# A change to a kernel

A Trainium2 kernel in raw Bass. Each change is traced through the code before it is run; then its result is given, and at the end why.

## The inputs

From the reference program:

~~~python
D_MODEL = 1024
BATCH = 1
SEQ = 256
DEPTH = 1
N_MEM = 256
D_MIX = D_MODEL
DN_HEADS = 4
DN_HEAD_DIM = 128
DN_WIDTH = DN_HEADS * DN_HEAD_DIM
CONV_WIDTH = 4
CHUNK = 64
S5_WIDTH = D_MIX - DN_WIDTH
S5_CH_PER_GROUP = 16
S5_GROUPS = S5_WIDTH // S5_CH_PER_GROUP
S5_STATE = 64
X_HEADS = 4
X_HEAD_DIM = D_MODEL // X_HEADS
D_FF = -(-8 * D_MODEL // (3 * 256)) * 256
EPS = 1e-6
OFF_Q = 0
OFF_K = OFF_Q + DN_WIDTH
OFF_V = OFF_K + DN_WIDTH
OFF_Z = OFF_V + DN_WIDTH
OFF_A = OFF_Z + DN_WIDTH
OFF_B = OFF_A + DN_HEADS
OFF_U = OFF_B + DN_HEADS
D_IN = OFF_U + S5_WIDTH
DEPTH_2 = 2
HEAD_DIM = 64
N_HEADS = D_MODEL // HEAD_DIM
N_SB_HEADS = N_HEADS // 2
N_MOBA_HEADS = N_HEADS - N_SB_HEADS
N_FOX_HEADS = N_HEADS
Q_BLOCK = 128
MOBA_BLOCK = 256
MOBA_TOPK = 3
ROPE_THETA = 10000.0
MEM_LEN = 256
XA_HEADS = 4
XA_HEAD_DIM = 64
XA_DIM = XA_HEADS * XA_HEAD_DIM
D_FF_2 = 2816
CONV_WIDTH_2 = 3
RMS_EPS = 1e-6
NEG_INF = -1e9
N_EVEN = (DEPTH_2 + 1) // 2
N_ODD = DEPTH_2 // 2
def setup_inputs(seed=0):
    out = dict(first_inputs(seed))
    for name, value in second_inputs(seed + 1).items():
        if name != "x":
            out[name + "_2"] = value
    return out
def setup_inputs(seed=0):
    import zlib
    import numpy as np
    out = dict(_drawn_inputs(seed))
    spreads = {}
    factors = {'norm_mix_g': 3.097,
     'dn_norm_g': 4.849,
     's5_a_re': 8.0,
     's5_a_im': 3.014,
     's5_b_re': 4.348,
     's5_b_im': 4.272,
     's5_c_re': 4.276,
     's5_c_im': 4.274,
     's5_log_dt': 3.15,
     's5_b_glu': 8.0,
     'norm_x_g': 8.0,
     'norm_mem_g': 8.0,
     'norm_ffn_g': 3.123,
     'norm_mix_g_2': 3.486,
     'norm_xa_g_2': 8.0,
     'norm_mem_g_2': 8.0,
     'norm_ffn_g_2': 2.951,
     'ffn_conv_b_2': 2.914,
     'final_norm_g_2': 2.791}
    for name, (base, spread) in spreads.items():
        noise = np.random.default_rng([zlib.crc32(name.encode()), seed]).standard_normal(out[name].shape)
        drawn = base * np.exp(spread * noise) if base else spread * noise
        out[name] = __import__('jax').numpy.asarray(drawn.astype(out[name].dtype))
    for name, factor in factors.items():
        out[name] = (out[name] * factor).astype(out[name].dtype)
    return out
~~~

## The kernel

This version passes the check below. Parts that the changes do not touch are left out, as marked.

~~~python
import itertools
from contextlib import ExitStack
import numpy as np
import concourse.bass as bass
from concourse import mybir
P = 128
T = 256
D = 1024
KD = D // P
TT = T // P
F32, F32R, BF16, I32 = mybir.dt.float32, mybir.dt.float32r, mybir.dt.bfloat16, mybir.dt.int32
ACT = mybir.ActivationFunctionType
# ... lines 13 to 15 left out
NF = 22
# ... lines 17 to 49 left out
SLOT = {x: s for s, x in enumerate(in_turn())}
ROW_OF = [ROW[name] + j for name, j in SLOT]
FIRST = {name: SLOT[name, 0] for name in ROW}
SHAPE = {name: (k, m) for name, _, k, m in LINEARS}
KIND = {name: kind for name, kind, _, _ in LINEARS}
STEPS = [(name, j) for name in ("w_in", "m_k1", "m_v1", "m_k0", "m_v0", "x_v", "x_k")
         for j in range(SHAPE[name][0] * SHAPE[name][1] // 8)]
ARG_AT = {4 + 3 * n: n for n in range(8)}
IN_AT = {5 + 3 * n: n for n in range(8)}
# ... lines 59 to 76 stand in the diff
ROPE_Q_AT = {2 * p + 1: p for p in range(4, 8)}
ROPE_K_AT = {2 * p + 2: p for p in range(4, 8)}
# ... lines 79 to 145 left out
    def inc(self, label, *events, by=1):
        sem = self.sem(label)
        self.counts[label] += by
        for e in events:
            assert e not in self.events, e
            self.events[e] = (label, self.counts[label])
        return sem, by
    def at(self, event):
        if self.known is None:
            return self.sem("first_pass"), 1
        label, value = self.known[event]
        return self.sem(label), value
# ... lines 158 to 168 left out
def build(nc, io, known):
    with ExitStack() as ctx:
        sig = Signals(nc, ctx, known)
        inc, at, last = sig.inc, sig.at, sig.last
# ... lines 173 to 188 left out
        R, MR1, MR2 = (sb(n, [P, T])[:] for n in ("rstd", "mem_rstd1", "mem_rstd2"))
        RC = sb("rstd_cols", [P, 3, TT])
        SQ = sb("squares", [P, 2, T])
        SMALL = sb("small", [P, 512])
        ONES_D = sb("ones_d", [P, P])
        MEM_SQ = sb("mem_squares", [P, 2, T])
# ... lines 195 to 197 left out
        bank = [PS[:, i, :] for i in range(8)]
# ... lines 199 to 207 left out
        def par(name, i=0, rows=slice(0, P), n=1):
            return PARS[rows, PAR[name] + i:PAR[name] + i + n]
# ... lines 210 to 214 left out
        eps_c, one_c, half_pi_c = con("eps", 1), con("one", 1), con("half_pi", 1)
# ... lines 216 to 236 left out
        CAX = area(8192, 16, 32)
# ... lines 238 to 241 left out
        ABBT = V1F[:, 0:1024].rearrange("p (a b c) -> p a b c", a=2, b=4)
        CARE, NCARE = (V1F[:, 1024 + 512 * i:1536 + 512 * i].rearrange("p (a b) -> p a b", a=16) for i in range(2))
        NCAIM = area(15360, 16, 32)
        LAG0 = area(15872, 4, 32)
# ... lines 246 to 249 left out
        BBT = area(17920, 2, 4, P)
# ... lines 251 to 264 left out
        GATE = sb("gates", [P, 2, T])
# ... lines 266 to 318 left out
        def _(pe):
# ... lines 320 to 408 left out
            def s5_turn():
# ... lines 410 to 416 left out
                ins.then_inc(*inc("s5_pe", "s5_turned"))
            def s5_lag0():
                pe.wait_ge(*at("s5_cneg"))
                for c, to in ((0, CRE), (1, CIM)):
                    for t in range(16):
                        q = 32 * (t % 4)
                        ins = mm(bank[5][q:q + 32, 32 * (t // 4):32 * (t // 4) + 32], BB[c][:, t, :], to[:, t, :],
                                 start=c == 0 and t < 4, stop=c == 1, tile_position=(0, q), skip_group_check=True)
                ins.then_inc(*inc("s5_pe", "s5_lag0_ps"))
            def s5_in(n):
                if n:
                    pe.wait_ge(*at(("s5_v", n - 1)))
                pe.wait_ge(*at("s5_bbt"))
                pe.wait_ge(*at(("u", n // 2)))
                for c in range(2):
                    for half, w in enumerate((ABBT, BBT)):
# ... lines 433 to 437 left out
                ins.then_inc(*inc("s5_pe", ("s5_bu", n)))
            def s5_out(g):
# ... lines 440 to 446 stand in the diff
                for t, q, _, _ in tiles:
                    mm(even[q:q + 32, :], LAG0[q:q + 32, g, :], U[q:q + 32, g, 0:P], start=True, stop=False,
                       tile_position=(q, q), skip_group_check=True)
                for i, (c, ca) in enumerate(((CRE, CARE), (NCRE, NCARE), (CIM, NCAIM), (CIM, NCAIM))):
# ... lines 451 to 504 left out
            def delta_y(l):
                pe.wait_ge(*at(("bk", min(l, 4))))
                if l:
                    pe.wait_ge(*at(("x", l)))
                b = take(("y", l))
                for n in range(8):
                    if l < 5:
                        for q, r in enumerate(BAND):
                            ins = mm(b[r, 32 * n:32 * n + 32], DTC[l % 3][r, n, :],
                                     XC[r, n, :] if l else con("ident32", 32, rows=r), start=True, stop=True,
                                     tile_position=(32 * q, 32 * q), skip_group_check=True)
                    elif l == 5:
                        for q in (0, 2):
                            ins = mm(b[BAND[q + 1], 32 * n:32 * n + 32], LT[BAND[q], n, 32 * q + 32:32 * q + 64],
                                     XC[BAND[q], n, :], start=True, stop=True, tile_position=(32 * q, 32 * q + 32),
                                     skip_group_check=True)
                    else:
                        ins = mm(b[64:128, 64 * n:64 * n + 64], LT[0:64, n, 64:128], X64[0:64, n, :], start=True,
                                 stop=True, tile_position=(0, 64), skip_group_check=True)
                ins.then_inc(*inc("delta_pe", ("y", l)))
# ... lines 525 to 583 left out
            def delta_on(i):
                pe.wait_ge(*at(("o_sq", i)))
                b = take(("on", i))
                mm(b[:, 0:T], con("ones_h", P), SQ[:, i % 2, :], start=True, stop=True).then_inc(
                    *inc("delta_pe", ("on", i)))
            def delta_vt():
                for half in range(2):
                    b = take(("vt", half))
# ... lines 592 to 594 left out
                    ins.then_inc(*inc("delta_pe", ("vt", half)))
                b = take("kt")
                for h in range(4):
                    ins = tp(b[:, h * P:(h + 1) * P], QKV[:, 4 + h, 0:P], ident)
                ins.then_inc(*inc("delta_pe", "kt"))
            for s, (name, j) in enumerate(STEPS):
# ... lines 601 to 607 stand in the diff
                                 stop=True, skip_group_check=True)
                    ins.then_inc(*inc("sums_done", ("sum", "mem2", KD - 1), ("sum", "mem1", KD - 1)))
                if s in OUT_AT:
                    s5_out(OUT_AT[s])
                middle = None
# ... lines 613 to 618 stand in the diff
                if s == KS_AT:
                    delta_ks()
                if s == VN1_AT:
                    delta_vn(1)
                if s == O1_AT:
                    delta_o1()
                for i in ON_AT.get(s, ()):
                    delta_on(i)
                if KIND[name] == "fm":
                    fm(name, j, x, lambda k: ("whole", ready, k), ahead_of={4: middle} if middle else ())
# ... lines 629 to 637 left out
                if s == 4:
                    s5_lag0()
                if s - 1 in L2_AT:
                    delta_l2(L2_AT[s - 1])
                if s == GATES_AT:
                    delta_gates()
                if s == BETA_AT:
# ... lines 645 to 662 stand in the diff
                    if name in ("m_o0", "m_o1") and m >= 2:
                        mean_square("f1" if name == "m_o0" else "f2", m - 2)
            residual("w_out", B, lambda k: ("mix_lo", "mix", k))
            HALF = (slice(0, 64), slice(64, 128))
# ... lines 667 to 929 left out
        def _(act):
            do = nc.scalar.activation
            done = [FIRST["x_v"]]
            def ahead(s):
                while done[0] <= min(s + SPLIT_SLOTS - 1, SLOTS - 1):
                    n = done[0]
                    act.wait_ge(*at(("w_raw", n)))
                    if not whole(n - SPLIT_SLOTS):
                        act.wait_ge(*at(("slot", n - SPLIT_SLOTS)))
                    do(WHI[:, n % SPLIT_SLOTS, :], RAW[:, n % RAW_SLOTS, :], ACT.Copy).then_inc(
                        *inc("w_hi_made", ("w_hi", n)))
                    done[0] += 1
# ... lines 942 to 945 left out
            def square(tag, m, src, ready, scale=1.0):
# ... lines 947 to 951 left out
                do(dst, src, ACT.Square, scale=scale).then_inc(*inc("squares", ("sq", tag, m)))
            def hi(tag, m, x, src, ready, after=None, key="a_hi"):
# ... lines 954 to 956 left out
                do(x[0][:, m, :], src, ACT.Copy).then_inc(*inc("input_hi", (key, tag, m)))
            def hi_gained(tag, m, x, src, g, ready):
                act.wait_ge(*at(ready))
                do(x[0][:, m, :], src, ACT.Copy, scale=par(g, m)).then_inc(*inc("input_hi", ("a_hi", tag, m)))
            def rstd(tag, dst, src=None, scale=1.0, rows=slice(0, P)):
                act.wait_ge(*at(("sum", tag, KD - 1)))
                do(dst, bank[2][:, 0:T] if src is None else src, ACT.Ln, bias=eps_c).then_inc(*inc("rstd", ("r_ln", tag)))
                act.wait_ge(*at(("r_ln", tag)))
                do(dst, dst, ACT.Exp, scale=-0.5).then_inc(*inc("rstd", ("r", tag)))
# ... lines 966 to 968 left out
            def s5_trig():
                act.wait_ge(*at("s5_turns"))
                do(SMALL[:, 96:112], SMALL[:, 80:96], ACT.Abs).then_inc(*inc("s5_act", "s5_abs"))
# ... lines 972 to 974 left out
                do(SMALL[:, 128:144], SMALL[:, 96:112], ACT.Sin, scale=-SIN_2PI, bias=par("half_pi")).then_inc(
# ... lines 976 to 978 left out
            do(SMALL[:, 0:16], par("log_dt", n=16), ACT.Exp).then_inc(*inc("s5_act", "s5_dt"))
            do(SMALL[0:4, 504:505], par("a_log", rows=slice(0, 4)), ACT.Exp).then_inc(*inc("s5_act", "exp_a_log"))
# ... lines 981 to 987 left out
            silu_set()
            act.wait_ge(*at("c_re"))
# ... lines 990 to 995 stand in the diff
            def s5_tables(n):
                er_, ei_ = TABLES[n % 2]
# ... lines 998 to 1000 left out
                do(ei_, TR, ACT.Sin, scale=SIN_2PI).then_inc(*inc("s5_act", ("s5_ei", n)))
                do(er_, TR, ACT.Abs).then_inc(*inc("s5_act", ("s5_eabs", n)))
                act.wait_ge(*at(("s5_eabs", n)))
                do(er_, er_, ACT.Sin, scale=-SIN_2PI, bias=half_pi_c).then_inc(*inc("s5_act", ("s5_e", n)))
            def conv_first(c):
                act.wait_ge(*at(("xs", c)))
                do(QKV[:, c, :], XS[:, c % 2, :], ACT.Copy, scale=par("conv_w", 36 + c)).then_inc(
# ... lines 1008 to 1011 left out
            def tok_out(name, nh, dst, i, tts=range(TT)):
                w = min(SHAPE[name][1], 4) * P
                for tt in tts:
                    act.wait_ge(*at((name, nh, tt)))
                    do(dst[:, tt, nh * w:(nh + 1) * w], acc((name, nh, tt))[:, 0:w], ACT.Copy,
                       scale=RC[:, i, tt:tt + 1]).then_inc(
                        *inc("tok_out", (name, "out", nh, tt), ("acc", (name, nh, tt))))
            turn = delta_banks(bank)
            def delta_l2_squares(i):
# ... lines 1021 to 1024 left out
                do(XS, QKV[:, 2 * i:2 * i + 2, :], ACT.Square).then_inc(*inc("delta_act", ("qk_sq", i)))
            def delta_l2_norm(i):
# ... lines 1027 to 1029 left out
                do(RN, turn[("l2", i)][0].rearrange("p (a b) -> p a b", a=2), ACT.Ln, bias=eps_c, scale=-1.0).then_inc(
                    *inc("delta_act", ("free", ("l2", i))))
                act.wait_ge(*last("delta_act"))
# ... lines 1033 to 1044 stand in the diff
                    act.wait_ge(*at(("dt_arg", half)))
                    do(DT[:, 4 * half:4 * half + 4, :], DT[:, 4 * half:4 * half + 4, :], ACT.Exp).then_inc(
                        *inc("delta_act", ("dt_exp", half)))
                    b = turn[("gb", half)][0].rearrange("p (a b) -> p a b", a=2)
                    do(E1[:, 2 * half:2 * half + 2, :], b[:, :, P:T], ACT.Exp).then_inc(
                        *inc("delta_act", ("free", ("gb", half))))
                act.wait_ge(*at("col_args"))
                do(SMALL[:, 436:444], SMALL[:, 436:444], ACT.Exp).then_inc(*inc("delta_act", "col_exps"))
            def delta_ys(l):
# ... lines 1054 to 1059 left out
                ins.then_inc(*inc("delta_act", ("ys", l), ("free", ("y", l))))
            def delta_s1():
                act.wait_ge(*at("s1"))
                do(S1, turn["s1"][0].rearrange("p (a b) -> p a b", a=4), ACT.Copy).then_inc(
                    *inc("delta_act", "s1s", ("free", "s1")))
            def delta_ot(c):
# ... lines 1066 to 1068 left out
                do(OT[:, :, c * P:(c + 1) * P], turn[("o", c)][0].rearrange("p (a b) -> p a b", a=4),
                   ACT.Copy).then_inc(*inc("delta_act", ("ot", c), ("free", ("o", c))))
            def delta_o_sq(i):
                if i >= 2:
                    act.wait_ge(*at(("on", i - 2)))
                act.wait_ge(*at(("ot", 1)))
                do(SQ[:, i % 2, :], OT[:, i, :], ACT.Square).then_inc(*inc("delta_act", ("o_sq", i)))
            def delta_on(i):
                act.wait_ge(*at(("on", i)))
                if i >= 2:
                    act.wait_ge(*at(("o_n", i - 2)))
                do(ORN[:, i % 2, :], turn[("on", i)][0][:, 0:T], ACT.Ln, bias=eps_c).then_inc(
                    *inc("delta_act", ("free", ("on", i))))
                act.wait_ge(*last("delta_act"))
                do(ORN[:, i % 2, :], ORN[:, i % 2, :], ACT.Exp, scale=-0.5).then_inc(*inc("delta_act", ("orn", i)))
            def delta_rhs():
                for half in range(2):
                    b = turn[("vt", half)][0]
                    act.wait_ge(*at(("vt", half)))
                    act.wait_ge(*at("cols_out"))
                    for i in range(4):
                        h, c = 2 * half + i // 2, i % 2
                        ins = do(RHS[:, 2 * h + c, :], b[:, i * P:(i + 1) * P], ACT.Copy,
                                 scale=SMALL[:, 420 + 8 * c + 4 + h:420 + 8 * c + 5 + h])
                    ins.then_inc(*inc("delta_act", ("rhs", half), ("free", ("vt", half))))
                act.wait_ge(*at("kt"))
                for h in range(4):
                    ins = do(KDEC[:, h, :], turn["kt"][0][:, h * P:(h + 1) * P], ACT.Copy,
                             scale=SMALL[:, 436 + h:437 + h])
                ins.then_inc(*inc("delta_act", "kdec", ("free", "kt")))
            def gained(tag, m, dst, src, g):
                act.wait_ge(*at(tag[0:4]))
                do(dst[:, m, :], src[:, m, :], ACT.Copy, scale=par(g, m)).then_inc(
                    *inc("mem_gained", ("whole", tag, m)))
            for s, (name, j) in enumerate(STEPS):
                if s in LEVEL_AT:
                    delta_ys(LEVEL_AT[s])
                if s == KS_AT:
                    delta_ot(0)
                if s == O1_AT:
                    delta_ot(1)
                    for i in range(2):
                        delta_o_sq(i)
                    ln_exp()
# ... lines 1113 to 1121 stand in the diff
                if 5 <= s < 17:
                    conv_first(s - 5)
                if 7 <= s < 19:
# ... lines 1125 to 1130 stand in the diff
                    m = MEM_SUMS_AT[s]
                    square("mem2", m, MEM2[:, m, :], "mem2")
                    square("mem1", m, MEM1[:, m, :], "mem1")
                if s in MEM2B_AT:
# ... lines 1135 to 1141 stand in the diff
                    silu_set()
                for m in MEM1_AT.get(s, ()):
                    act.wait_ge(*at("mem1"))
                    act.wait_ge(*at(("slot", FIRST["m_v1"] + 1)))
                    do(BH[:, m, :], MEM1[:, m, :], ACT.Copy, scale=par("g_mem", m)).then_inc(
# ... lines 1147 to 1150 left out
                if s == 26:
                    act.wait_ge(*at("ab"))
# ... lines 1153 to 1159 stand in the diff
                if s in L2_AT:
                    delta_l2_squares(L2_AT[s])
                if name in ("m_v0", "m_v1") and j == 1:
                    act.wait_ge(*at(("rc", "mem2")))
                    tok_out(name, 0, VM[:, int(name[3]), :, :], 2)
                if name == "x_v" and j % 4 == 3:
                    act.wait_ge(*at(("rc", "mem1")))
# ... lines 1167 to 1173 stand in the diff
                    do(YS, YS, ACT.Gelu_apprx_tanh).then_inc(*inc("delta_act", "gelu"))
                if 40 <= s < 44:
                    m = s - 40
                    hi("glu", m, A, YS[:, m, :], "gelu", after=("slot", FIRST["m_v0"] + 1), key="glu_hi")
            def glu_out(m):
                ahead(FIRST["glu"] + m // 2)
# ... lines 1180 to 1185 stand in the diff
                glu_out(m)
            for m in range(4):
                hi("mix", 4 + m, B, YS[:, m, :], ("y_g", m), key="mix_hi")
            def residual(name, tag, g):
                K, M = SHAPE[name]
                for m in range(KD):
                    ahead(FIRST[name] + (m * K + K - 1) // 8)
                    hi_gained(tag, m, A, H[:, m, :], g, ("h", tag, m))
                    square(tag, m, H[:, m, :], ("h", tag, m))
                ahead(FIRST[name] + K * M // 8)
# ... lines 1196 to 1206 left out
            def values_hi(tag, p, src, n=1):
                act.wait_ge(*at(("o", tag, p)))
                do(BH[:, p * n:(p + 1) * n, :], src, ACT.Copy).then_inc(*inc("values_hi", ("o_hi", tag, p)))
# ... lines 1210 to 1217 left out
            def x_turned(h):
# ... lines 1219 to 1221 left out
                do(XPROBT[:, h % 2, :, :], bank[2 + h].rearrange("p (a b) -> p a b", a=2), ACT.Copy).then_inc(
# ... lines 1223 to 1232 left out
            def pair_turned(tag, p):
# ... lines 1234 to 1237 left out
                do(turned[p], PS[:, b:b + 2, 0:384], ACT.Copy).then_inc(*inc("probs_turned", ("pt", tag, p)))
# ... lines 1239 to 1243 left out
            def memory_turned(tag, h):
                act.wait_ge(*at(("tp", tag, h)))
                do(MPROBT[h // 2][:, h % 2, :, :], bank[2 + h].rearrange("p (a b) -> p a b", a=2), ACT.Copy).then_inc(
# ... lines 1247 to 1273 left out
            def rope_angles():
                act.wait_ge(*at("rope_arg"))
                do(SIN, RT, ACT.Sin).then_inc(*inc("rope_act", "sin"))
                do(COS, RT, ACT.Abs).then_inc(*inc("rope_act"))
                act.wait_ge(*last("rope_act"))
                do(COS, COS, ACT.Sin, scale=-1.0, bias=half_pi_c).then_inc(*inc("rope_act", "cos"))
            def ffn(name, tag, tag_next, g_next, conv=None):
                silu_set()
                s = FIRST[name]
                for f in range(NF + 1):
                    if f < NF:
                        for g in range(2):
                            ahead(s)
                            s += 1
                            if conv is not None:
# ... lines 1289 to 1291 left out
                                do(FC[:, 2 * (f % 2) + g, :], FS[:, 2 * (f % 3) + g, :], ACT.Identity,
                                   scale=par(f"cw{conv}", 88 + g * NF + f), bias=par(f"cb{conv}", g * NF + f)).then_inc(
# ... lines 1294 to 1323 left out
            do(MR2, MR2, ACT.Exp, scale=-0.5).then_inc(*inc("rstd", "mx0_second"))
            def sb_logs(p):
# ... lines 1326 to 1329 left out
                do(a, PS[:, b:b + 2, 0:384], ACT.Abs).then_inc(*inc("sb_act"))
                act.wait_ge(*last("sb_act"))
                do(a, a, ACT.Exp, scale=-1.0).then_inc(*inc("sb_act"))
                act.wait_ge(*last("sb_act"))
                do(a, a, ACT.Ln, bias=one_c).then_inc(*inc("sb_act", ("sb_ln", p)))
            def sb_weights(p):
                act.wait_ge(*at(("sb_arg", p)))
                do(SBA[p % 2], SBA[p % 2], ACT.Exp).then_inc(*inc("sb_act", ("sb_a", p)))
# ... lines 1338 to 1364 left out
            do(CK[0:96, :], CQ[0:96, :], ACT.Abs).then_inc(*inc("rope_act"))
            act.wait_ge(*last("rope_act"))
            do(CK[0:96, :], CK[0:96, :], ACT.Exp, scale=-1.0).then_inc(*inc("rope_act"))
            act.wait_ge(*last("rope_act"))
            do(CK[0:96, :], CK[0:96, :], ACT.Ln, bias=one_c[0:96, :]).then_inc(*inc("rope_act", "fox_ln"))
# ... lines 1370 to 1389 left out
        def _(dve):
            v = nc.vector
            done = [FIRST["x_v"]]
            def ahead(s):
                while done[0] <= min(s + SPLIT_SLOTS - 1, SLOTS - 1):
                    n = done[0]
                    if not lo_on_pool(n):
                        dve.wait_ge(*at(("w_hi", n)))
                        v.tensor_tensor(WLO[:, n % SPLIT_SLOTS, :], RAW[:, n % RAW_SLOTS, :],
                                        WHI[:, n % SPLIT_SLOTS, :].bitcast(F32), ALU.subtract).then_inc(
                            *inc("w_lo_made", ("w_lo", n)))
                    done[0] += 1
# ... lines 1402 to 1404 left out
            def lo_gained(tag, m, x, src, g):
                dve.wait_ge(*at(("a_hi", tag, m)))
                v.scalar_tensor_tensor(x[1][:, m, :], src, par(g, m), x[0][:, m, :].bitcast(F32),
                                       ALU.mult, ALU.subtract).then_inc(*inc("input_lo", ("a_lo", tag, m)))
            def lo(tag, m, x, src, key=("a_hi", "a_lo")):
                dve.wait_ge(*at((key[0], tag, m)))
                v.tensor_tensor(x[1][:, m, :], src, x[0][:, m, :].bitcast(F32), ALU.subtract).then_inc(
                    *inc("input_lo", (key[1], tag, m)))
            v.memset(ONES_D[:], 1.0 / D).then_inc(*inc("vector_step", "ones"))
# ... lines 1414 to 1419 left out
            v.reciprocal(den, den).then_inc(*inc("vector_step", "s5_den"))
# ... lines 1421 to 1423 left out
            for m in range(KD):
                v.tensor_scalar(XG[:, m, :], H[:, m, :], par("g_mix", m), None, ALU.mult).then_inc(
# ... lines 1426 to 1429 left out
            def s5_inputs():
# ... lines 1431 to 1437 left out
                step(v.tensor_tensor(BBX[1], BRE, wide(ci), ALU.mult), label="s5_vec")
                v.tensor_tensor(BB[0], BB[0], BBX[0], ALU.subtract)
                step(v.tensor_tensor(BB[1], BB[1], BBX[1], ALU.add), "s5_bb", label="s5_vec")
            def s5_inputs_before():
                v.tensor_tensor(ABB[0], BB[0], wide(a_real), ALU.mult)
                v.tensor_tensor(ABX[0], BB[1], wide(a_imag), ALU.mult)
                v.tensor_tensor(ABB[1], BB[1], wide(a_real), ALU.mult)
# ... lines 1445 to 1456 stand in the diff
                v.tensor_tensor(CARE, CRE, wide(a_real), ALU.mult)
                step(v.tensor_tensor(CAX, CIM, wide(a_imag), ALU.mult), label="s5_vec")
# ... lines 1459 to 1468 stand in the diff
                for j in range(2):
                    ins = v.tensor_scalar(TI[:, j, :], even_times, turns[:, 2 * n + j:2 * n + j + 1], ROUND,
                                          ALU.mult, ALU.add)
                step(ins, label="s5_vec")
                step(v.tensor_scalar(TI, TI, ROUND, None, ALU.subtract), label="s5_vec")
                for j in range(2):
                    ins = v.scalar_tensor_tensor(TR[:, j, :], even_times, turns[:, 2 * n + j:2 * n + j + 1],
                                                 TI[:, j, :], ALU.mult, ALU.subtract)
                ins.then_inc(*inc("s5_vec", ("s5_arg", n)))
            def s5_scan(n):
# ... lines 1479 to 1485 left out
                else:
                    dve.wait_ge(*at("s5_lag0_ps"))
# ... lines 1488 to 1492 left out
                step(v.tensor_tensor(vi_, vi_, TI, ALU.subtract), label="s5_vec")
# ... lines 1494 to 1497 left out
                ins.then_inc(*inc("s5_vec", ("s5_z", n)))
            def s5_back(n):
                er_, ei_ = TABLES[n % 2]
                vr_, vi_ = TURNED[n % 2]
                dve.wait_ge(*at(("s5_z", n)))
# ... lines 1503 to 1506 left out
                ins.then_inc(*inc("s5_vec", ("s5_x", n)))
            def s5_y(g):
                dve.wait_ge(*at(("s5_c", g)))
                halves = lambda x: x.rearrange("p (t k) -> p t k", t=2)
                v.scalar_tensor_tensor(YS[:, g, :].rearrange("p (k t) -> p t k", t=2), halves(U[:, g, :]),
                                       par("s5_d", g), halves(bank[2][:, T:2 * T]), ALU.mult, ALU.add).then_inc(*inc("s5_vec", ("s5_y", g)))
# ... lines 1513 to 1522 left out
            def w_in_out(m):
                dve.wait_ge(*at(("w_in", m)))
                t = ("w_in", m)
                if m < 4:
                    dst, ev = U[:, m, :], ("u", m)
                elif m < 16:
                    dst, ev = XS[:, m % 2, :], ("xs", m - 4)
                elif m < 20:
                    dst, ev = Z[:, m - 16, :], ("z", m - 16)
                if 6 <= m < 16:
                    dve.wait_ge(*at(("conv", m - 6)))
                if m < 4:
                    even_odd = lambda x: x.rearrange("p (k t) -> p t k", t=2)
                    v.tensor_tensor(dst.rearrange("p (t k) -> p t k", t=2), even_odd(acc(t)[:, 0:T]), even_odd(R[:]),
                                    ALU.mult).then_inc(*inc("w_in_out", ev, ("acc", t)))
                elif m < 20:
                    v.tensor_tensor(dst, acc(t)[:, 0:T], R[:], ALU.mult).then_inc(*inc("w_in_out", ev, ("acc", t)))
                else:
                    v.tensor_tensor(GATE[0:4, 0, :], acc(t)[0:4, 0:T], R[0:4, :], ALU.mult)
                    v.tensor_tensor(GATE[32:36, 1, :], acc(t)[32:36, 0:T], R[32:36, :], ALU.mult).then_inc(
                        *inc("w_in_out", "ab", ("acc", t)))
# ... lines 1544 to 1547 left out
            def scaled(name, m, dst, r, scale=1.0):
                t = (name, m)
                dve.wait_ge(*at((name, m)))
                v.scalar_tensor_tensor(dst, acc(t)[:, 0:T], scale, r, ALU.mult, ALU.mult).then_inc(
# ... lines 1552 to 1556 left out
                v.scalar_tensor_tensor(QKV[:, 2 * i:2 * i + 2, :], QKV[:, 2 * i:2 * i + 2, :],
                                       P ** -0.5 if i < 2 else 1.0, RN, ALU.mult, ALU.mult).then_inc(
                    *inc("delta_vec", ("qk_n", i)))
# ... lines 1560 to 1566 stand in the diff
                step(v.tensor_tensor(GATE[0:4, 0, :], GATE[0:4, 0, :], sp_, ALU.add))
                step(v.tensor_scalar(sp_, GATE[0:4, 0, :], SMALL[0:4, 504:505], -1.0, ALU.mult, ALU.mult))
# ... lines 1569 to 1575 stand in the diff
                    dve.wait_ge(*at(name))
                    step(v.tensor_copy(COL.rearrange("p (c x) -> p c x", c=2)[:, :, 4 * i:4 * i + 4],
                                       turn[name][0][:, 0:8].rearrange("p (c x) -> p c x", c=2)),
                         ("free", name), *(["cols_out"] if i else []))
                for half in range(2):
                    dve.wait_ge(*at(("gb", half)))
                    for i in range(4):
                        h, c = 2 * half + i // 2, i % 2
                        ins = v.tensor_scalar(DT[:, 4 * half + i, :],
                                              turn[("gb", half)][0][:, (h % 2) * T + c * P:(h % 2) * T + (c + 1) * P],
                                              COL[:, 8 * c + h:8 * c + h + 1], 0.0, ALU.subtract, ALU.min)
                    g_last = turn[("gb", half)][0].rearrange("p (a b) -> p a b", a=2)[:, :, P - 1]
                    v.tensor_tensor(SMALL[:, 436 + 2 * half:438 + 2 * half], g_last, COL[:, 2 * half:2 * half + 2],
                                    ALU.subtract).then_inc(*inc("delta_vec", ("dt_arg", half)))
# ... lines 1590 to 1624 left out
            def delta_first():
                dve.wait_ge(*at(("bk", 0)))
                v.tensor_tensor(XTC, id32, DTC[0], ALU.subtract).then_inc(*inc("delta_vec", ("xt", 0)))
                dve.wait_ge(*at(("y", 0)))
                v.tensor_tensor(XC, id32, eight(("y", 0)), ALU.subtract).then_inc(
# ... lines 1630 to 1674 left out
            def delta_o_norm(i):
                dve.wait_ge(*at(("orn", i)))
                step(v.scalar_tensor_tensor(OT[:, i, :], OT[:, i, :], par("dn_g"), ORN[:, i % 2, :], ALU.mult,
                                            ALU.mult), ("o_n", i), label="delta_vec")
                v.tensor_tensor(OT[:, i, :], OT[:, i, :], Z[:, i, :], ALU.mult).then_inc(
                    *inc("delta_vec", ("o_n2", i)))
            for s, (name, j) in enumerate(STEPS):
# ... lines 1682 to 1695 left out
                ahead(s)
                for m in MEM1_AT.get(s, ()):
                    dve.wait_ge(*at(("a_hi", "mem1", m)))
                    v.scalar_tensor_tensor(BL[:, m, :], MEM1[:, m, :], par("g_mem", m), BH[:, m, :].bitcast(F32),
                                           ALU.mult, ALU.subtract).then_inc(*inc("input_lo", ("whole", "mem1", m)))
# ... lines 1701 to 1703 left out
                    s5_arg(ARG_AT[s])
                if s in SCAN_AT:
# ... lines 1706 to 1717 stand in the diff
                if s == 1:
# ... lines 1719 to 1728 stand in the diff
                    s5_y(Y_AT[s])
                if s - 1 in L2_AT:
                    delta_norm(L2_AT[s - 1])
                if s == GATES_AT - 1:
                    delta_gate_rows()
                if s == GATES_AT:
                    delta_cols()
                if s == GATES_AT + 1:
                    delta_decays()
                if s == KK_AT:
# ... lines 1739 to 1741 left out
                        couple(l)
                if s == Y0_AT:
# ... lines 1744 to 1749 stand in the diff
                v.tensor_tensor(YS[:, m, :], YS[:, m, :], SG[:, m, :], ALU.mult).then_inc(
                    *inc("delta_vec", ("y_g", m)))
# ... lines 1752 to 1757 left out
            def square_sum(tag, m):
                if m and tag in SUMMED:
# ... lines 1760 to 1762 left out
                    v.tensor_tensor(SS, SS, SQ[:, sq_slot(tag, m), :], ALU.add).then_inc(
# ... lines 1764 to 1777 left out
            def values_lo(tag, p, src, n=1):
                dve.wait_ge(*at(("o_hi", tag, p)))
                s = slice(p * n, (p + 1) * n)
                v.tensor_tensor(BL[:, s, :], src, BH[:, s, :].bitcast(F32), ALU.subtract).then_inc(
# ... lines 1782 to 1784 left out
            def head_max(tag, key, b, o, e):
                dve.wait_ge(*at(("s", tag, key)))
                to = SMALL[:, o + e:o + e + 3].rearrange("p (a b) -> p a b", b=1)[:, 0:3:2, 0]
                v.tensor_reduce(to, b.rearrange("p (a b) -> p a b", a=2), AX.X, ALU.max, negate=True).then_inc(
# ... lines 1789 to 2048 left out
        def _(pool):
# ... lines 2050 to 2100 left out
            def lo_part(n):
                if lo_on_pool(n):
                    pool.wait_ge(*at(("w_hi", n)))
                    g.tensor_tensor(WLO[:, n % SPLIT_SLOTS, :], RAW[:, n % RAW_SLOTS, :],
                                    WHI[:, n % SPLIT_SLOTS, :].bitcast(F32), ALU.subtract).then_inc(
                        *inc("w_lo_pool", ("w_lo", n)))
            for m in range(1, KD):
                for i, tag in enumerate(("mem2", "mem1")):
# ... lines 2109 to 2111 left out
                    g.tensor_tensor(MEM_SQ[:, i, :], MEM_SQ[:, i, :], SQ[:, sq_slot(tag, m), :], ALU.add).then_inc(
# ... lines 2113 to 2116 left out
            for n in range(FIRST["x_v"], SLOTS):
                lo_part(n)
        return sig.events
def delta_banks(bank):
# ... lines 2121 to 2132 stand in the diff
    for i, s in enumerate(steps):
        b = (5, 6, 7)[i % 3] if i < 4 else (6, 7, 3, 4, 5)[(i - 4) % 5]
# ... lines 2135 to 2197 left out
def kernel(**inputs):
# ... lines 2199 to 2201 left out
    w_in = a["w_in"][0]
# ... lines 2203 to 2225 left out
    def put(name, x, rows=P):
# ... lines 2227 to 2273 left out
~~~

## The check

Each version is built for the chip and then run in the instruction-level simulator with its race detector on. The run must end, and the outputs must be finite and agree with the reference within bounds. A version can fail by a data race, a semaphore race, a deadlock, NaN or inf, wrong values, a read of memory that it has not written, or a refusal by the build. The simulator fills memory that was never written with NaN and refuses most reads of bytes that still belong to an earlier tile.

## Change 1, to the kernel above

~~~diff
--- before.py
+++ after.py
@@ -59,18 +59,18 @@
 SCAN_AT = {6 + 3 * n: n for n in range(8)}
 TABLES_AT = {5 + 3 * n: n for n in range(8)}
 BACK_AT = {7 + 3 * n: n for n in range(8)}
-OUT_AT = {11 + 6 * g: g for g in range(4)}
-Y_AT = {12 + 6 * g: g for g in range(4)}
+OUT_AT = {13: 0, 18: 1, 24: 2, 29: 3}
+Y_AT = {14: 0, 19: 1, 25: 2, 30: 3}
 L2_AT = {25 + i: i for i in range(4)}
-GATES_AT, BETA_AT, KK_AT, Y0_AT = 29, 30, 31, 32
-LEVEL_AT = {33 + i: i + 1 for i in range(6)}
-VT_AT = 34
-VN0_AT, KS_AT, VN1_AT, O1_AT = 39, 40, 41, 42
-ON_AT = {43: (0, 1), 44: (2, 3)}
+GATES_AT, BETA_AT, KK_AT, Y0_AT = 29, 30, 31, 33
+LEVEL_AT = {34 + i: i + 1 for i in range(6)}
+VT_AT = 32
+VN0_AT, KS_AT, VN1_AT, O1_AT = 40, 41, 42, 43
+ON_AT = {44: (0, 1)}
 MEM2B_AT = {6 + m: m for m in range(KD)}
 MEM2A_AT = {14 + m: m for m in range(KD)}
 MEM1_AT = {25 + i: range(2 * i, 2 * i + 2) for i in range(4)}
-MEM_SUMS_AT = {6 + m: m for m in range(KD)}
+MEM_SUMS_AT = {11 + m: m for m in range(KD)}
 SB_SCORES_AT = {2 * p + 2: p for p in range(4)}
 SB_CUM_AT = {2 * p + 4: p for p in range(4)}
 SB_VALUES_AT = {2 * p + 5: p for p in range(4)}
@@ -440,7 +440,7 @@
                 if g:
                     pe.wait_ge(*at(("s5_y", g - 1)))
                 pe.wait_ge(*at(("s5_x", 2 * g + 1)))
-                for e in ("s5_ncre", "s5_ncare", "s5_lag0"):
+                for e in ("s5_ncre", "s5_ncare", "s5_ncaim", "s5_lag0"):
                     pe.wait_ge(*at(e))
                 tiles = [(4 * g + i, 32 * i, PRODUCTS[i // 2], i % 2) for i in range(4)]
                 even, odd = (bank[2][:, T + P * i:T + P * (i + 1)] for i in range(2))
@@ -601,7 +601,7 @@
                 x, ready = {"w_in": (XG, "x"), "m_k1": (MEM2B, "mem2b"), "m_v1": (MEM2B, "mem2b"),
                             "m_k0": (MEM2, "mem2a"), "m_v0": (MEM2, "mem2a"), "x_v": (B, "mem1"),
                             "x_k": (B, "mem1")}[name]
-                if s == 15:
+                if s == 20:
                     for i, tag in enumerate(("mem2", "mem1")):
                         pe.wait_ge(*at(("ssq", tag, KD - 1)))
                         ins = mm(bank[5][:, i * T:(i + 1) * T], ONES_D[:], MEM_SQ[:, i, :], start=i == 0,
@@ -613,6 +613,8 @@
                 if s in LEVEL_AT:
                     delta_y(LEVEL_AT[s])
                     middle = lambda: delta_p(LEVEL_AT[s])
+                if s == Y0_AT:
+                    middle = lambda: delta_y(0)
                 if s == VN0_AT:
                     delta_vn(0)
                     middle = delta_s1
@@ -645,18 +647,18 @@
                     delta_betas()
                 if s == KK_AT:
                     delta_kk()
-                if s == 17:
+                if s == 22:
                     rstd_cols("mem2", MR2, bank[6])
                     rstd_cols("mem1", MR1, bank[7])
                 if s in IN_AT:
                     s5_in(IN_AT[s])
-                if s == Y0_AT:
-                    delta_y(0)
                 if s == VT_AT:
                     delta_vt()
             glu = lambda m: fm("glu", m, A, lambda k: ("glu_lo", "glu", k))
             for m in range(4):
                 glu(m)
+                if m < 2:
+                    delta_on(2 + m)
             def residual(name, x, x_ready, ahead_of=()):
                 for m in range(KD):
                     fm(name, m, x, x_ready, ahead_of=ahead_of if m == 0 else ())
@@ -990,6 +992,15 @@
             do(NCRE, CRE, ACT.Copy, scale=-1.0).then_inc(*inc("s5_act", "s5_ncre"))
             act.wait_ge(*at("c_im"))
             do(CIM, CIM, ACT.Copy, scale=-1.0).then_inc(*inc("s5_act", "s5_cneg"))
+            def s5_channel_major():
+                act.wait_ge(*at("s5_turned"))
+                for first, to in ((3, BBT), (6, ABBT)):
+                    for c in range(2):
+                        ins = do(to[:, c, :, :], bank[first + c][:, :].rearrange("p (a b) -> p a b", a=4), ACT.Copy)
+                ins.then_inc(*inc("s5_act", "s5_bbt"))
+            def s5_lag0():
+                act.wait_ge(*at("s5_lag0_ps"))
+                do(LAG0, bank[5][:, 0:P].rearrange("p (a b) -> p a b", a=4), ACT.Copy).then_inc(*inc("s5_act", "s5_lag0"))
             def s5_ncare():
                 act.wait_ge(*at("s5_care"))
                 do(NCARE, CARE, ACT.Copy, scale=-1.0).then_inc(*inc("s5_act", "s5_ncare"))
@@ -1033,12 +1044,12 @@
                 do(RN, RN, ACT.Exp, scale=-0.5).then_inc(*inc("delta_act", ("rn", i)))
             def delta_gate_rows():
                 act.wait_ge(*at("ab"))
-                do(SMALL[0:4, 160:416], GATE[0:4, 0, :], ACT.Abs, bias=par("dt_bias", rows=slice(0, 4))).then_inc(
+                do(MEM_SQ[0:4, 0, :], GATE[0:4, 0, :], ACT.Abs, bias=par("dt_bias", rows=slice(0, 4))).then_inc(
                     *inc("delta_act"))
                 act.wait_ge(*last("delta_act"))
-                do(SMALL[0:4, 160:416], SMALL[0:4, 160:416], ACT.Exp, scale=-1.0).then_inc(*inc("delta_act"))
+                do(MEM_SQ[0:4, 0, :], MEM_SQ[0:4, 0, :], ACT.Exp, scale=-1.0).then_inc(*inc("delta_act"))
                 act.wait_ge(*last("delta_act"))
-                do(SMALL[0:4, 160:416], SMALL[0:4, 160:416], ACT.Ln, bias=one_c[0:4, :]).then_inc(
+                do(MEM_SQ[0:4, 0, :], MEM_SQ[0:4, 0, :], ACT.Ln, bias=one_c[0:4, :]).then_inc(
                     *inc("delta_act", "softplus_ln"))
             def delta_exps():
                 for half in range(2):
@@ -1113,9 +1124,7 @@
                 if s in ON_AT:
                     for i in ON_AT[s]:
                         delta_on(i)
-                    if s + 1 in ON_AT:
-                        for i in ON_AT[s + 1]:
-                            delta_o_sq(i)
+                        delta_o_sq(i + 2)
                 ahead(s)
                 if s == VN0_AT:
                     delta_s1()
@@ -1125,6 +1134,10 @@
                     conv_silu(s - 7)
                 if s in TABLES_AT:
                     s5_tables(TABLES_AT[s])
+                if s == 4:
+                    s5_channel_major()
+                if s == 5:
+                    s5_lag0()
                 if s == 6:
                     s5_ncare()
                 if s in MEM_SUMS_AT:
@@ -1135,7 +1148,7 @@
                     gained("mem2b", MEM2B_AT[s], MEM2B, MEM2, "g2_mem1")
                 if s in MEM2A_AT:
                     gained("mem2a", MEM2A_AT[s], MEM2, MEM2, "g2_mem0")
-                if s == 15:
+                if s == 20:
                     ln_exp()
                     rstd("mem2", MR2, bank[5][:, 0:T])
                     rstd("mem1", MR1, bank[5][:, T:2 * T])
@@ -1153,7 +1166,6 @@
                     do(GATE[32:36, 1, :], GATE[32:36, 1, :], ACT.Sigmoid).then_inc(*inc("delta_act", "beta_rows"))
                     ln_exp()
                 if s == 27:
-                    act.wait_ge(*at(("s5_z", 7)))
                     delta_gate_rows()
                 if s - 1 in L2_AT:
                     delta_l2_norm(L2_AT[s - 1])
@@ -1167,7 +1179,7 @@
                     tok_out(name, j // 4, V1, 1)
                 if s == GATES_AT + 1:
                     delta_exps()
-                if s == VT_AT:
+                if s == VT_AT + 1:
                     delta_rhs()
                 if s == 37:
                     act.wait_ge(*at(("s5_y", 3)))
@@ -1180,6 +1192,9 @@
                 act.wait_ge(*at(("glu", m)))
                 do(SG[:, m, :], acc(("glu", m))[:, 0:T], ACT.Sigmoid,
                    bias=par("b_glu", m)).then_inc(*inc("delta_act", ("sg", m), ("acc", ("glu", m))))
+            ahead(FIRST["glu"])
+            for i in (2, 3):
+                delta_on(i)
             for m in range(4):
                 hi("mix", m, B, OT[:, m, :], ("o_n2", m), after=("slot", FIRST["x_k"] + 7), key="mix_hi")
             for m in range(4):
@@ -1445,12 +1460,6 @@
                 step(v.tensor_tensor(ABX[1], BB[0], wide(a_imag), ALU.mult), label="s5_vec")
                 v.tensor_tensor(ABB[0], ABB[0], ABX[0], ALU.subtract)
                 step(v.tensor_tensor(ABB[1], ABB[1], ABX[1], ALU.add), "s5_abb", label="s5_vec")
-            def s5_channel_major():
-                dve.wait_ge(*at("s5_turned"))
-                for first, to in ((3, BBT), (6, ABBT)):
-                    for c in range(2):
-                        ins = v.tensor_copy(to[:, c, :, :], bank[first + c][:, :].rearrange("p (a b) -> p a b", a=4))
-                ins.then_inc(*inc("vector_step", "s5_bbt"))
             def s5_outputs():
                 dve.wait_ge(*at("c_re"))
                 dve.wait_ge(*at("s5_cneg"))
@@ -1459,10 +1468,7 @@
                 step(v.tensor_tensor(CARE, CARE, CAX, ALU.add), "s5_care", label="s5_vec")
                 v.tensor_tensor(NCAIM, CIM, wide(a_real), ALU.mult)
                 step(v.tensor_tensor(CAX, CRE, wide(a_imag), ALU.mult), label="s5_vec")
-                v.tensor_tensor(NCAIM, NCAIM, CAX, ALU.subtract)
-                dve.wait_ge(*at("s5_lag0_ps"))
-                v.tensor_copy(LAG0, bank[5][:, 0:P].rearrange("p (a b) -> p a b", a=4)).then_inc(
-                    *inc("s5_vec", "s5_lag0"))
+                v.tensor_tensor(NCAIM, NCAIM, CAX, ALU.subtract).then_inc(*inc("s5_vec", "s5_ncaim"))
             even_times = con("trow", T).rearrange("p (k t) -> p t k", t=2)[:, 0, :]
             def s5_arg(n):
                 dve.wait_ge(*at(("s5_e", n - 1) if n else "s5_abb"))
@@ -1560,7 +1566,7 @@
             COL = SMALL[:, 420:436]
             def delta_gate_rows():
                 dve.wait_ge(*at("softplus_ln"))
-                sp_ = SMALL[0:4, 160:416]
+                sp_ = MEM_SQ[0:4, 0, :]
                 dve.wait_ge(*at("exp_a_log"))
                 step(v.tensor_scalar(GATE[0:4, 0, :], GATE[0:4, 0, :], par("dt_bias", rows=slice(0, 4)), 0.0,
                                      ALU.add, ALU.max))
@@ -1569,7 +1575,7 @@
                 for c in range(2):
                     s = slice(c * P, (c + 1) * P)
                     ins = v.tensor_tensor_scan(GATE[0:4, 0, s], one_c[0:4, :].to_broadcast([4, P]),
-                                               SMALL[0:4, 160 + c * P:160 + (c + 1) * P], 0.0, ALU.mult, ALU.add)
+                                               MEM_SQ[0:4, 0, c * P:(c + 1) * P], 0.0, ALU.mult, ALU.add)
                 ins.then_inc(*inc("vector_step", "g_rows"))
             def delta_cols():
                 for i, name in enumerate(("g_cols", "b_cols")):
@@ -1706,12 +1712,9 @@
                     s5_scan(SCAN_AT[s])
                 if s in BACK_AT:
                     s5_back(BACK_AT[s])
-                if s == 4:
-                    w_in_out(4)
-                    s5_channel_major()
                 if s == 5:
                     s5_outputs()
-                if name == "w_in" and s != 4:
+                if name == "w_in":
                     w_in_out(j)
                 if s == 0:
                     s5_inputs()
@@ -1719,10 +1722,11 @@
                     s5_inputs_before()
                 if name in ("m_k0", "m_k1"):
                     l = int(name[3])
+                    dve.wait_ge(*at(("r", "mem2")))
                     scaled(name, j, KM[:, l, j, :], MR2[:])
                 if name == "x_k":
                     scaled("x_k", j, K1[:, j, :], MR1[:])
-                if s == 17:
+                if s == 22:
                     cols("mem2", 2, bank[6])
                     cols("mem1", 1, bank[7])
                 if s in Y_AT:
@@ -1744,6 +1748,9 @@
                     delta_first()
                 if 40 <= s < 44:
                     lo("glu", s - 40, A, YS[:, s - 40, :], ("glu_hi", "glu_lo"))
+            ahead(FIRST["glu"])
+            for i in (2, 3):
+                delta_o_norm(i)
             ahead(FIRST["glu"] + 1)
             def glu_gate(m):
                 dve.wait_ge(*at(("sg", m)))
@@ -2121,12 +2128,9 @@
     steps = [("l2", i) for i in range(4)] + [("gb", 0), ("gb", 1), "g_cols", "b_cols", ("bb", 0), ("bb", 1)]
     for half in range(2):
         steps += [("kk", half), ("qk", half)]
-    steps.append(("y", 0))
-    for s in sorted(LEVEL_AT):
-        l = LEVEL_AT[s]
+    steps += [("vt", 0), ("vt", 1), "kt", ("y", 0)]
+    for l in range(1, 7):
         steps += [("y", l), ("p2", l), ("p1", l)] if l < 6 else [("y", l), ("p1", l)]
-        if s == VT_AT:
-            steps += [("vt", 0), ("vt", 1), "kt"]
     steps += [("vn", 0), "s1", "ks", ("o", 0), ("vn", 1), ("o", 1)]
     steps += [("on", i) for i in range(4)]
     turn, last_in = {}, {}
~~~

### Trace

1. The hunks in order.
- Constants: `OUT_AT`, `Y_AT`, `Y0_AT`, `LEVEL_AT`, `VT_AT` 34 to 32, `VN0_AT` to `O1_AT`, `ON_AT`, `MEM_SUMS_AT` 6+m to 11+m.
- PE `s5_out`: also waits `s5_ncaim`.
- PE: memory sums at s 15 to 20 (bank 5).
- PE: `delta_y(0)` becomes `middle` at s=33; `rstd_cols` 17 to 22 (banks 6, 7); `delta_on(2)` and `(3)` go between glu tiles.
- ACT: gains `s5_channel_major` (banks 3, 4, 6, 7 to BBT, ABBT) at s=4 and `s5_lag0` (bank 5 to LAG0) at s=5.
- ACT: gate scratch moves from `SMALL[0:4,160:416]` to `MEM_SQ[0:4,0,:]`; the `("s5_z", 7)` wait goes; `delta_o_sq(i + 2)` follows `delta_on(i)`.
- ACT: rstd to s=20, `delta_rhs` to `VT_AT + 1` = 33, tail `delta_on(2)`, `(3)`.
- DVE: loses the two copies, gains the `s5_ncaim` increment, reads MEM_SQ, waits `("r","mem2")`, runs `cols` at 22, and normalises 2 and 3 in the tail.
- `delta_banks`: vt0, vt1, kt come before y0.

2. Slot numbers. w_in has 21 slots (0..20), m_k1 21-22, m_v1 23-24, m_k0 25-26, m_v0 27-28, x_v 29-36, x_k 37-44. Is MR2 ready at s=21? `scaled` now follows `dve.wait_ge(*at(("r", "mem2")))`, which ACT raises at s=20. The line closes it.

3. Memory squares. Square m now runs at 11+m, and `gained("mem2a", ...)` overwrites MEM2[m] in place at 14+m. For m=0 that is 11 against 14; m=4, 15 against 18; m=7, 18 against 21. The square reads first on the same queue, and before the overwrite ACT has also waited for a sum that follows that square. PE at s=20 waits `("ssq", tag, KD - 1)`, raised only after the s=18 squares. Closed.

4. MEM_SQ as gate scratch. `MEM_SQ` is [P,2,T], so `[0:4,0,:]` is 4 by 256 and the scan halves are 128 each. The last earlier reader is the PE sum at s=20. ACT passes `act.wait_ge(*at(("sum", tag, KD - 1)))` in `rstd` at s=20 and writes at s=27. GATE is ordered by `at("ab")`. The removed `s5_z` wait went with the SMALL range, which this function no longer writes. Closed.

5. Moved S5 copies. ACT may read PSUM and write SBUF. `s5_channel_major` waits `s5_turned`; `s5_in` waits `s5_bbt`. `s5_lag0` waits `s5_lag0_ps`; `s5_out` waits `s5_lag0`. NCAIM lost the order it had through the DVE's lag0 copy, and the new `s5_ncaim` event and wait restore it. Bank 5 is rewritten at s=20, after PE waited `s5_lag0` at s=13. Does ACT block? At s=4 it needs only PE's transposes, and `s5_arg(0)` at DVE s=4 comes before the table at ACT s=5. No cycle appears. Whether CAX or CARE alias the transposed inputs is left out.

6. S5 outputs. `s5_out(0)` at 13 needs `("s5_x", 1)`, produced at DVE s=10; g=1 at 18 needs n=3 (16); g=3 at 29 needs n=7 (28). `s5_y(g)` falls at 14, 19, 25, 30, while `s5_back(2g+2)` falls at 13, 19, 25 and precedes `s5_y` inside a slot. Formerly `s5_y` at 12, 18, 24 came first, so its `("s5_c", g)` wait already covered the product buffers. Whether `s5_back` itself waits for `s5_c` is in left-out lines. No deadlock follows: PE issues `s5_out(0)` before slot 13's linear.

7. Delta banks. Index 14 vt0 is bank 6, vt1 7, kt 3, y0 4, y1 5, p2 6, p1 7. PE takes in that order: `delta_vt` at the end of 32, `delta_y(0)` in 33, `delta_y(1)` at 34. ACT frees vt and kt in `delta_rhs` at 33, before `delta_ys(1)` at 34. Slots 33 to 36 of x_v ran a `middle` before as well. Order and frees agree.

8. Tail. `delta_o_sq(2)` waits `("on", 0)`, issued by PE at 44; `delta_on(2)` on PE follows glu(0). ACT runs `ahead(FIRST["glu"])` then `delta_on(2)`, which waits `("o_n", 0)`. DVE runs `ahead` and `delta_o_norm(2)` before any `glu_gate`. PE needs glu(0) and glu(1) accumulators before `delta_on(3)`, and ACT frees those later; two accumulators suffice. No cycle in the printed lines.

9. The earlier `delta_rhs`. Its reads are: `turn[("vt", half)]` after `("vt", half)`; COL after `cols_out`; `turn["kt"]` after `kt`; and, for KDEC, `scale=SMALL[:, 436 + h:437 + h]`. Who writes 436..439 last? `delta_exps` at ACT s=30: `do(SMALL[:, 436:444], SMALL[:, 436:444], ACT.Exp).then_inc(*inc("delta_act", "col_exps"))`. No line in `delta_rhs` waits `col_exps`. Both are ACT instructions, but the Trainium skill's VectorE page says that a same-engine read-after-write needs a semaphore, and names a ScalarE accumulator output used as the next op's `scale` as read stale. The code treats ACT likewise: `delta_o_sq` waits ACT's own `("ot", 1)`.

10. What ordered it before? At old s=34 the loop top ran `delta_ys(1)` at 33 and `delta_ys(2)` at 34 ahead of `delta_rhs`. `ys(1)` increments `delta_act` past `col_exps`; y(2) waits `("x", 2)`, downstream of level 1, so ACT's wait for y(2) implied `col_exps`. Now `delta_ys(1)` is at 34, after `delta_rhs` at 33.

11. Does another chain replace it? Order on `delta_act` at s=30: dt_exp 0, free gb0, dt_exp 1, free gb1, col_exps. kk0 takes bank 7, so PE needs free gb1, one count short of `col_exps`. vt1 takes bank 7 from kk0, so `("vt", 1)` carries knowledge at least up to free gb1. `kt` takes bank 3 from qk0 in the same way. `tok_out` at s=32 waits on PE work whose weights were split ahead of time. A weight-ring wait in `ahead(33)`, or a `col_exps` wait in a left-out DVE line, could close it.

12. Weighing. Most moves carry their events. The first exposed access is KDEC's scale read of `SMALL[:, 436:440]` at s=33 against the Exp at s=30, whose ordering went through `delta_ys(2)`. The second is the product overwrite in `s5_back`, which rests on unseen lines. Both would be reported as data races; neither is certain, because hidden chains may order them. The forecast is a data race, by a narrow margin over a pass.

Verdict before the run: it fails with a data race (chance of passing: 45 in 100).

### Result

The version passed the check. It also gave the right result on a Trainium2 chip.

## Why change 1 passed

A near version failed with a data race:

~~~text
RaceCondition: Single-core race (core 0)
READ(mem_rstd2) without proper synchronization with prior op WRITE(mem_rstd2) which is Activation instruction #99, but this READ is only synchronized with Activation instructions through #96.
Prior Instruction I-11333 : ACT Activation wait:S[rstd]>=3 out=[dt.float32@mem_rstd2_set:[[256, 128], [1, 256]]] in=[dt.float32@mem_rstd2_set:[[256, 128], [1, 256]], 0, -0.5, 0] func=ActivationFunctionType.Exp  update:S[rstd]++1
[cut]
~~~

From that version to this one:

~~~diff
--- before.py
+++ after.py
@@ -1193,4 +1193,5 @@
                 do(SG[:, m, :], acc(("glu", m))[:, 0:T], ACT.Sigmoid,
                    bias=par("b_glu", m)).then_inc(*inc("delta_act", ("sg", m), ("acc", ("glu", m))))
+            ahead(FIRST["glu"])
             for i in (2, 3):
                 delta_on(i)
@@ -1722,4 +1723,5 @@
                 if name in ("m_k0", "m_k1"):
                     l = int(name[3])
+                    dve.wait_ge(*at(("r", "mem2")))
                     scaled(name, j, KM[:, l, j, :], MR2[:])
                 if name == "x_k":
~~~

The easiest place to break was the read of MR2 at s=21. The change moves `rstd("mem2", MR2, bank[5][:, 0:T])` on ACT from s=15 to s=20, and `cols("mem2", 2, bank[6])` on DVE from 17 to 22. `scaled(name, j, KM[:, l, j, :], MR2[:])` still starts at s=21 for m_k1, so it now precedes the `cols` work that used to come first and that depends on the finished rstd. The added `dve.wait_ge(*at(("r", "mem2")))` orders it after the Exp.

The near version lacks that wait. Its message names a read of `mem_rstd2` unordered with I-11333, an Exp with scale -0.5 that waits `S[rstd]>=3`. This matches the second instruction of `rstd`. The reader was synchronized only through Activation #96, while the write is #99. The message as printed does not name the reader. Two lines differ between the versions: `ahead(FIRST["glu"])` stands in ACT's tail, after all these slots, and cannot order this read; the other is the wait just before this `scaled`, and with it the race is gone.

The rule is the checker's: a read needs a semaphore path from the other engine's write. The message states it, and the Bass rules require cross-engine waits.

The trace in hindsight. Step 2 found and closed the real risk. Steps 9 to 12 lost the forecast. From "No line in `delta_rhs` waits `col_exps`" they went to a race by a narrow margin. Step 11 allowed that a weight-ring wait in `ahead(33)` or a left-out line could carry the order, but gave that too little weight.

Step 11 looked at what PE inherits from bank frees, but not at DVE's `ahead(s)`. At s=31 it can wait `("w_hi", n)` for a split that ACT issues at s=31, after `col_exps` at s=30, and it runs before the `KK_AT` work. If that work frees qk0's bank, which kt takes, ("kt") carries the order. This is a likely path, conditional on `lo_on_pool` and the unprinted body; the run shows only that no race was met.

Step 9 also stretched the skill page: its ScalarE case is an accumulator output used by the next op, not a result three slots old.

Step 8's "two accumulators suffice" had no printed count behind it. Step 12's second suspicion, `s5_back`, raised no race in the passing version either.

To carry over. When a producer moves later in a slot schedule, or the work that carried its order to another engine does, check every reader on that engine that now comes before that work for an explicit wait. Here the reader at s=21 comes after the producer's new slot 20 but before `cols` at 22. Before calling a missing direct wait a race, follow the order through third engines, weight-split waits included.
